# A change to a kernel

A Trainium2 kernel in Tile. Each change is traced through the code before it is run; then its result is given, and at the end why.

## The inputs

From the reference program:

~~~python
D_MODEL = 1024
BATCH = 1
SEQ = 256
DEPTH = 2
DEC_BATCH = 8
DEC_SEQ = 4
PAST_LEN = 2048
PAGE_SIZE = 128
N_MIXERS = 2
N_GDN_LAYERS = (DEPTH + 1) // 2
N_SSM_LAYERS = DEPTH // 2
CONV_WIDTH = 4
EPS = 1e-6
GDN_QK_HEADS = 8
GDN_V_HEADS = 16
GDN_HEAD_DIM = 128
GDN_QK_DIM = GDN_QK_HEADS * GDN_HEAD_DIM
GDN_V_DIM = GDN_V_HEADS * GDN_HEAD_DIM
GDN_CONV_DIM = 2 * GDN_QK_DIM + GDN_V_DIM
GDN_PROJ = GDN_CONV_DIM + GDN_V_DIM + 2 * GDN_V_HEADS
GDN_CHUNK = 64
SSM_D_INNER = 2 * D_MODEL
SSM_HEAD_DIM = 64
SSM_HEADS = SSM_D_INNER // SSM_HEAD_DIM
SSM_GROUPS = 4
SSM_STATE = 128
SSM_CONV_DIM = SSM_D_INNER + 2 * SSM_GROUPS * SSM_STATE
SSM_PROJ = SSM_D_INNER + SSM_CONV_DIM + SSM_HEADS
SSM_CHUNK = 64
FFN_HIDDEN = ((-(-8 * D_MODEL // 3) + 255) // 256) * 256
kernel_name = "hybrid_gdn_ssd_adaln_decode_step"
~~~

The reference program's inputs, by name, type and shape:

~~~text
x_prompt: float32 [1, 256, 1024]
x_sample: float32 [8, 4, 1024]
c_prompt: float32 [1, 1024]
c_sample: float32 [8, 1024]
state_gdn: float32 [1, 8, 16, 128, 128]
state_gdn_conv: float32 [1, 8, 3, 4096]
state_ssm: float32 [1, 8, 32, 64, 128]
state_ssm_conv: float32 [1, 8, 3, 3072]
w_mod: float32 [2, 1024, 6144]
b_mod: float32 [2, 6144]
norm_mix: float32 [2, 1024]
norm_ffn: float32 [2, 1024]
norm_final: float32 [1024]
gdn_w_in: float32 [1, 1024, 6176]
gdn_conv_w: float32 [1, 4, 4096]
gdn_a_log: float32 [1, 16]
gdn_dt_bias: float32 [1, 16]
gdn_norm: float32 [1, 128]
gdn_w_out: float32 [1, 2048, 1024]
ssm_w_in: float32 [1, 1024, 5152]
ssm_conv_w: float32 [1, 4, 3072]
ssm_conv_b: float32 [1, 3072]
ssm_a_log: float32 [1, 32]
ssm_dt_bias: float32 [1, 32]
ssm_d: float32 [1, 32]
ssm_norm: float32 [1, 2048]
ssm_w_out: float32 [1, 2048, 1024]
ffn_w_gate_up: float32 [2, 1024, 5632]
ffn_w_down: float32 [2, 2816, 1024]
~~~

## The kernel

This version passes the check below. Parts that the changes do not touch are left out, as marked.

~~~python
from contextlib import ExitStack
import concourse.bass as bass
import concourse.tile as tile
from concourse import mybir
from concourse._compat import with_exitstack
F32 = mybir.dt.float32
F32R = mybir.dt.float32r
I32 = mybir.dt.int32
AF = mybir.ActivationFunctionType
ALU = mybir.AluOpType
ADD, SUB, MUL, MIN, MAX = ALU.add, ALU.subtract, ALU.mult, ALU.min, ALU.max
P = 128
NP_ = 256
NS = 32
NT = NP_ + NS
NB = 8
DM = 1024
KD = DM // P
# ... lines 19 to 22 left out
def tile_hybrid_step(ctx: ExitStack, tc: tile.TileContext, I, O, dbg=None, stop=None):
    nc = tc.nc
    V, S, G, T, SY = nc.vector, nc.scalar, nc.gpsimd, nc.tensor, nc.sync
# ... lines 26 to 28 left out
    const = ctx.enter_context(tc.tile_pool(name="const", bufs=1))
# ... lines 30 to 32 left out
    pss = ctx.enter_context(tc.tile_pool(name="pss", bufs=1, space=bass.MemoryType.PSUM))
    dram = ctx.enter_context(tc.tile_pool(name="dram", bufs=1, space=bass.MemoryType.DRAM))
    def pm(shape, name, tag="f"):
        t = psm.tile([P, 512], F32, tag=tag, name=name)
        n = 1
        for s in shape[1:]:
            n *= s
        v = t[:shape[0], :n]
        if len(shape) == 3:
            v = v.rearrange("p (a b) -> p a b", a=shape[1])
        elif len(shape) == 4:
            v = v.rearrange("p (a b c) -> p a b c", a=shape[1], b=shape[2])
        return v
    def mm(out, lhsT, rhs, start=True, stop=True):
        T.matmul(out, lhsT=lhsT, rhs=rhs, start=start, stop=stop)
    def stt(out, a, s, b, o0, o1):
        V.scalar_tensor_tensor(out=out, in0=a, scalar=s, in1=b, op0=o0, op1=o1)
    def tt(out, a, b, op):
        V.tensor_tensor(out=out, in0=a, in1=b, op=op)
    def ts(out, a, s1, s2, o0, o1=ALU.bypass):
        V.tensor_scalar(out=out, in0=a, scalar1=s1, scalar2=s2, op0=o0, op1=o1)
    def act(out, a, f, bias=0.0, scale=1.0, accum=None):
        if accum is None:
            S.activation(out=out, in_=a, func=f, bias=bias, scale=scale)
        else:
            S.activation(out=out, in_=a, func=f, bias=bias, scale=scale, accum_out=accum)
    def cp(out, a):
        S.activation(out=out, in_=a, func=AF.Copy)
    ident = const.tile([P, P], F32, name="ident")
    ones = const.tile([P, P], F32, name="ones")
    triU = const.tile([P, P], F32, name="triU")
    mKQ = const.tile([P, 2, P], F32, name="mKQ")
    mS = const.tile([P, 2, P], F32, name="mS")
    lstS = const.tile([P, P], F32, name="lstS")
    strict32 = const.tile([P, 32], F32, name="strict32")
    eps = const.tile([P, 1], F32, name="eps")
    def sel(ap, pattern, base, cm, op=ALU.is_ge, fill=0.0):
        G.affine_select(out=ap, in_=ap, pattern=pattern, compare_op=op, fill=fill, base=base,
                        channel_multiplier=cm)
# ... lines 72 to 87 left out
    lastS = const.tile([P, P], F32, name="lastS")
# ... lines 89 to 94 left out
    hh = const.tile([P, KD, NT], F32R, name="hh")
    hl = const.tile([P, KD, NT], F32R, name="hl")
    vT = [const.tile([P, P], F32, name=f"vT{i}") for i in range(4)]
    csT = const.tile([P, KD, 32], F32, name="csT")
    with tc.tile_pool(name="boot", bufs=1) as bp:
# ... lines 100 to 107 left out
        xt = []
# ... lines 109 to 129 left out
        for i, (t, n) in enumerate(xt):
            for g in range(2):
                px = pm([P, 4, P], "px")
# ... lines 133 to 143 left out
    nwssm = vT[3][:, 0:16]
# ... lines 145 to 147 left out
    def raw_tile(name):
        return wp.tile([P, 1024], F32, tag="raw", name=name, bufs=4)
    def sqt(name):
        return wp.tile([P, NT], F32, tag="sq", name=name, bufs=3)
    def mod_steps(l, s, m):
# ... lines 153 to 163 left out
        pt = pm([P, 2, P], "pt")
# ... lines 165 to 178 left out
    def fill(n=1):
        while n > 0 and todo:
            try:
                next(todo[0])
                n -= 1
            except StopIteration:
                todo.pop(0)
# ... lines 186 to 188 left out
    class Norm:
        def add(self, k):
            if k == 0:
                self.ss = pm([P, NT], "ss", "m")
            sq = sqt("sq")
# ... lines 194 to 216 left out
    def residual(k, ps, gt):
        stt(x[:, k, 0:NP_], ps[:, 0:NP_], gt[:, k, 0:1], x[:, k, 0:NP_], MUL, ADD)
        u = wp.tile([P, NS], F32, tag="ru", name="ru", bufs=2)
        tt(u.rearrange("p (b t) -> p b t", t=4), ps[:, NP_:NT].rearrange("p (b t) -> p b t", t=4),
           gt[:, k, 1:9].unsqueeze(2).to_broadcast([P, NB, 4]), MUL)
        tt(x[:, k, NP_:NT], x[:, k, NP_:NT], u, ADD)
    def dense_chunk(ps, W, c0, k0, nk, nK, xh, xl):
        r = raw_tile("rw")
        n = nk * 256
        SY.dma_start(r[:, :n].rearrange("p (k c) -> p k c", c=256),
                     W[k0 * P:(k0 + nk) * P, c0:c0 + 256].rearrange("(k p) c -> p k c", p=P))
# ... lines 228 to 230 left out
        tt(wl[:, :n], r[:, :n], wh[:, :n].bitcast(F32), SUB)
        for m in range(2):
            for k in range(nk):
                o = k * 256 + m * P
                kk = k0 + k
                mm(ps[m], wh[:, o:o + P], xh[:, kk, :], start=(kk == 0), stop=False)
                mm(ps[m], wl[:, o:o + P], xh[:, kk, :], start=False, stop=False)
                mm(ps[m], wh[:, o:o + P], xl[:, kk, :], start=False, stop=(kk == nK - 1))
            yield
    def dense_g(ps, W, c0, nK, xh, xl):
        ps.extend(psd.tile([P, NT], F32, tag="d", name="pd") for _ in range(2))
        for k0 in range(0, nK, 4):
            yield from dense_chunk(ps, W, c0, k0, min(4, nK - k0), nK, xh, xl)
    def dense(W, c0, nK, xh, xl):
        ps = []
        for _ in dense_g(ps, W, c0, nK, xh, xl):
            pass
        return ps
    def weave(*work):
        work = [(g, n) for g, n in work if g is not None]
        top = max(n for _, n in work)
        done = [0] * len(work)
        for i in range(1, top + 1):
            for w, (g, n) in enumerate(work):
                while done[w] * top < i * n:
                    done[w] += 1
                    next(g, None)
# ... lines 258 to 263 stand in the diff
    def dense32(W, c0, xh, xl):
        ps = psd.tile([P, NT], F32, tag="d", name="pd")
        r = raw_tile("rw32")
        rv = r[:, :KD * 32].rearrange("p (k c) -> p k c", c=32)
        SY.dma_start(rv, W[:, c0:c0 + 32].rearrange("(k p) c -> p k c", p=P))
        wh = wp.tile([P, 1024], F32R, tag="wh", name="wh32", bufs=2)
        wl = wp.tile([P, 1024], F32R, tag="wl", name="wl32", bufs=2)
        G.memset(wh.bitcast(F32), 0.0)
        G.memset(wl.bitcast(F32), 0.0)
        whv = wh.rearrange("p (k c) -> p k c", c=P)
        wlv = wl.rearrange("p (k c) -> p k c", c=P)
        cp(whv[:, :, 0:32], rv)
        tt(wlv[:, :, 0:32], rv, whv[:, :, 0:32].bitcast(F32), SUB)
        for k in range(KD):
            mm(ps, whv[:, k, :], xh[:, k, :], start=(k == 0), stop=False)
            mm(ps, wlv[:, k, :], xh[:, k, :], start=False, stop=False)
            mm(ps, whv[:, k, :], xl[:, k, :], start=False, stop=(k == KD - 1))
        return ps
    def newton_rsqrt(sp, out, a, n, nm):
        y = sp.tile([P, n], F32, tag=nm + "y", name="ny")
        u = sp.tile([P, n], F32, tag=nm + "u", name="nu")
        ts(y.bitcast(I32), a.bitcast(I32), -0.5, 1597463007.0, MUL, ADD)
        for it in range(3):
            tt(u, y, y, MUL)
            stt(u, u, -0.5, a, MUL, MUL)
            stt(out if it == 2 else y, u, 1.5, y, ADD, MUL)
    def softplus(sp, y, n, nm):
        m = sp.tile([P, n], F32, tag=nm + "m", name="spm")
        e = sp.tile([P, n], F32, tag=nm + "e", name="spe")
        q = sp.tile([P, n], F32, tag=nm + "q", name="spq")
        p = sp.tile([P, n], F32, tag=nm + "p", name="spp")
        ts(m, y, 0.0, None, MAX)
        stt(e, y, -1.0, y, MUL, MIN)
        act(e, e, AF.Exp)
        ts(q, e, 2.0, None, ADD)
        V.reciprocal(out=q, in_=q)
        tt(e, e, q, MUL)
        tt(q, e, e, MUL)
        ts(p, q, 1.0 / 17.0, None, MUL)
        for k in range(7, 0, -1):
            stt(p, p, 1.0 / (2 * k + 1), q, ADD, MUL)
        stt(p, p, 1.0, e, ADD, MUL)
        stt(y, p, 2.0, m, MUL, ADD)
# ... lines 307 to 310 left out
    class Conv:
# ... lines 312 to 315 left out
        def group(self, g):
            sp = self.sp
            ht = sp.tile([24, 512], F32, tag="ht", name="ht", bufs=1)
# ... lines 319 to 325 left out
        def block(self, ps, c):
            sp, cw = self.sp, self.cw
# ... lines 328 to 355 left out
        def silu(a, out_p, out_s, split=False):
            src = a[:, 0:256]
            act(out_p, src.rearrange("p (c t) -> p c t", c=2) if split else src, AF.Silu)
            act(out_s.rearrange("p (b t) -> p b t", t=4), smp(a), AF.Silu)
# ... lines 360 to 366 left out
        for h2 in range(2):
# ... lines 368 to 376 left out
    def gdn(gt1, nrm):
        W = I["gdn_w_in"][0]
        gst = ExitStack()
        gp = gst.enter_context(tc.tile_pool(name="gp", bufs=1))
        sp = gst.enter_context(tc.tile_pool(name="gsp", bufs=2))
        pj = gst.enter_context(tc.tile_pool(name="gpj", bufs=16))
        pjt = lambda dt, n: pj.tile([P, 576], dt, tag="pj", name=n)
        dtb = gp.tile([P, 16], F32, name="dtb")
        nea = gp.tile([P, 16], F32, name="nea")
# ... lines 386 to 389 left out
        p0s = ExitStack()
        p0 = p0s.enter_context(tc.tile_pool(name="gp0", bufs=1))
# ... lines 392 to 415 left out
        pcu = pm([16, 256], "pcu")
        for c in range(2):
            mm(pcu[:, c * P:(c + 1) * P], g[:, c, :], triU)
        cumT = p0.tile([16, 256], F32, name="cumT")
        cp(cumT, pcu)
        pca = pm([4, P], "pca")
        mm(pca, gA, mS[:, 1, :])
        cumST = p0.tile([4, P], F32, name="cumST")
        cp(cumST, pca)
        cumd = dram.tile([16, 256], F32, name="cumd")
        cumq = dram.tile([4, 32, 32], F32, name="cumq")
        cumsd = dram.tile([4, P], F32, name="cumsd")
# ... lines 428 to 432 left out
        pcx = pm([P, 3, 16], "pcx")
# ... lines 434 to 437 left out
        cum = gp.tile([P, 2, 16], F32, name="cum")
# ... lines 439 to 441 left out
        cumA = gp.tile([P, 4], F32, name="cumA")
# ... lines 443 to 450 left out
        cbs = gp.tile([P, 4, P], F32, name="cbs")
        SY.dma_start(cbs, cumsd[:].partition_broadcast(P))
        plast = pm([P, 2, 16], "plast")
# ... lines 454 to 465 left out
        ss = gp.tile([P, 2, 18], F32, name="ssq")
# ... lines 467 to 479 left out
        cv = Conv(sp, cwg, I["state_gdn_conv"][0], 32, O[3][0, 0], O[7][0], False)
# ... lines 481 to 483 left out
        def z_pair(j):
            r, q = j // 4, j % 4
            ps = []
            yield from dense_g(ps, W, 4096 + j * 256, KD, hh, hl)
            zs = sp.tile([P, 2, 256], F32, tag="zs", name="zs", bufs=4)
            for e in range(2):
                act(zs[:, e, :], ps[e][:, 0:NP_], AF.Silu)
                act(zsm[:, r, e, q, :], ps[e][:, NP_:NT], AF.Silu)
            zss[j] = zs
            yield
# ... lines 494 to 523 left out
        def s0_products(r, kms):
            for xx in range(2):
                G.tensor_copy(kms[xx].rearrange("p (b y) -> p b y", y=132)[:, :, 0:128].rearrange(
                    "p b (q t) -> p b q t", q=4)[:, :, :, 0:4],
                    kqs[:, r, xx].rearrange("p q (b t) -> p b q t", t=4))
            pa = pss.tile([P, 2, 256], F32, tag="s", name="spa")
            for b in range(NB):
                s0 = raw_tile("s0")
                SY.dma_start(s0.rearrange("p (h v) -> p h v", h=8),
                             I["state_gdn"][0, b, 8 * r:8 * r + 8].rearrange("h k v -> k h v"))
                for xx in range(2):
                    for q in range(4):
                        mm(pa[32 * q:32 * q + 32, xx, :],
                           kms[xx][:, b * P + 32 * q:b * P + 32 * q + 32], s0[:, 256 * q:256 * q + 256],
                           start=(b == 0 and xx == 0), stop=(b == NB - 1 and xx == 1))
                yield
            cp(KSQ[:, r].rearrange("p x e v -> p x (e v)"), pa)
        with tc.tile_pool(name="gp1", bufs=1) as p1:
            Kt = p1.tile([P, 2, 8, P], F32, name="Kt")
            ksr = p1.tile([P, 8, NS], F32, name="ksr")
            D = p1.tile([P, 32, 32], F32, name="D")
# ... lines 545 to 602 left out
            for jj in range(31):
                n, w = 31 - jj, jj + 1
                tm = p1.tile([P, 256], F32, tag="ftm", name="ftm")
                tv = tm[:, 0:n * w].rearrange("p (i c) -> p i c", c=w)
# ... lines 607 to 611 left out
            kms = [p1.tile([P, 1056], F32, name=f"kms{xx}") for xx in range(2)]
# ... lines 613 to 627 left out
        p2 = gst.enter_context(tc.tile_pool(name="gp2", bufs=2))
        ogt = {}
        def c1(n):
            return p2.tile([P, 2, P], F32, tag="c1", name=n, bufs=3)
        def fac(n):
            return p2.tile([P, 2, 2, P], F32, tag=n, name=n)
# ... lines 634 to 639 left out
        def pre(j):
# ... lines 641 to 644 left out
            cb = p2.tile([P, 2, 2, P], F32, tag="cb", name="cb", bufs=1)
# ... lines 646 to 652 left out
            for c in range(2):
# ... lines 654 to 662 left out
                pt = pm([P, P], "pkt2")
# ... lines 664 to 686 left out
        def scan(j):
            vt, zs = vts.pop(j), zss.pop(j)
            PP, U, Kd = pres.pop(j)
            hs_ = lambda a, c, e: a[:, c, 2 * j + e:2 * j + e + 1]
# ... lines 691 to 753 left out
        def sample(r):
# ... lines 755 to 759 left out
            cb = cbs[:, 2 * r:2 * r + 2, :]
# ... lines 761 to 785 left out
            t2 = c1("ss")
# ... lines 787 to 789 left out
            tt(epA[:, r], t2, p, SUB)
            po = apply_n([cb[:, e, :] for e in range(2)], epA[:, r])
            yield
            tt(qo, po, qo, ADD)
            oss = p2.tile([P, 2], F32, tag="soss", name="soss")
            for e in range(2):
                act(junk, qo[:, e, :], AF.Square, accum=oss[:, e:e + 1])
            ts(oss, oss, rq2[:, 16 + r:17 + r], 1.0 / P, MUL, MUL)
            ts(oss, oss, EPS, None, ADD)
            rr = p2.tile([P, 2], F32, tag="srr", name="srr")
            newton_rsqrt(p2, rr, oss, 2, "n2")
            ts(rr, rr, rq[:, 16 + r:17 + r], None, MUL)
            pO = pm([P, 2, P], "spO")
            for e in range(2):
                ts(qo[:, e, :], qo[:, e, :], rr[:, e:e + 1], None, MUL)
                T.transpose(pO[:, e, :], qo[:, e, :], ident)
            yield
            zv = zsm[:, r].rearrange("p e q t -> p (e q t)")
            stt(zv, pO.rearrange("p e t -> p (e t)"), nwg, zv, MUL, MUL)
            yield
        def sample_out(r, qs):
            for q in qs:
                oh, ol = ogt[4 * r + q]
                og = zsm[:, r, :, q, :]
                cp(oh[:, :, NP_:NT], og)
                tt(ol[:, :, NP_:NT], og, oh[:, :, NP_:NT].bitcast(F32), SUB)
# ... lines 816 to 835 stand in the diff
                 (seq(v_pair(4), z_pair(4), mods(4)), 16),
# ... lines 837 to 845 stand in the diff
        if dbg is not None and "ogh" in dbg:
            for j in range(8):
                SY.dma_start(dbg["ogh"][:, 2 * j:2 * j + 2], ogt[j][0].bitcast(F32))
                SY.dma_start(dbg["ogl"][:, 2 * j:2 * j + 2], ogt[j][1].bitcast(F32))
        flush()
        run(proj)
        gst.close()
    def ffn(l, gt2, nrm, late):
        fst = ExitStack()
        fp = fst.enter_context(tc.tile_pool(name=f"ffn{l}", bufs=1))
        ah = fp.tile([P, KF, NT], F32R, name="ah")
        al = fp.tile([P, KF, NT], F32R, name="al")
        W, WD = I["ffn_w_gate_up"][l], I["ffn_w_down"][l]
        work = late(fst)
        for p_ in range(KF // 2):
            pg = dense(W, p_ * 256, KD, hh, hl)
            gs = []
            for m in range(2):
                t = fp.tile([P, NT], F32, tag="gs", name="gs", bufs=4)
                act(t, pg[m], AF.Silu)
                gs.append(t)
            pu = dense(W, FFN + p_ * 256, KD, hh, hl)
            for m in range(2):
                k = 2 * p_ + m
# ... lines 870 to 872 left out
                tt(al[:, k, :], t, ah[:, k, :].bitcast(F32), SUB)
            fill(2)
            for _ in range(2):
                next(work, None)
        flush()
        for _ in work:
            pass
        for _ in out_proj(WD, KF, ah, al, gt2, nrm):
            pass
        fst.close()
# ... lines 883 to 890 left out
    def late_gdn(fst):
        lp = fst.enter_context(tc.tile_pool(name="lateg", bufs=1))
# ... lines 893 to 897 left out
        for h2 in range(2):
# ... lines 899 to 901 left out
            pattern(lp, pk.rearrange("p a b -> p (a b)"), [KB[v][:, 512 * h2:512 * h2 + 512] for v in range(2)],
                    [(cK[:, v:v + 1], mK[:, v:v + 1]) for v in range(2)], 512, "lk")
        ddA = lp.tile([P, 4, P], F32, name="ddA")
        for i in range(4):
            ts(ddA[:, i, :], epA[:, i // 2, i % 2, :], bteA[:, i:i + 1], None, MUL)
        DB = lp.tile([P, 2, 4, 256], F32R, name="DB")
        for q in range(4):
            pd = pm([P, 512], "ld")
            mm(pd, selB[:, q, :], ddA.rearrange("p a b -> p (a b)"))
# ... lines 911 to 913 left out
        for b in range(NB):
            bq, v = b // 2, b % 2
            s = slice(32 * bq, 32 * bq + 32)
            for r in range(2):
                s0 = lp.tile([P, 1024], F32, tag="st", name="s0u", bufs=4)
                s0v = s0.rearrange("p (h v) -> p h v", h=8)
                SY.dma_start(s0v, I["state_gdn"][0, b, 8 * r:8 * r + 8].rearrange("h k v -> k h v"))
                for q2 in range(2):
                    pu = pm([P, 4, P], "lu")
                    for i in range(2):
                        q = 2 * q2 + i
                        mm(pu[:, 2 * i:2 * i + 2, :].rearrange("p e v -> p (e v)"),
                           KB[v][s, (4 * r + q) * P:(4 * r + q + 1) * P], DB[s, r, q, :])
                    for i in range(4):
                        h = 4 * q2 + i
                        stt(s0v[:, h, :], s0v[:, h, :], elS[:, 2 * r + h % 2, h // 2, b:b + 1], pu[:, i, :], MUL, ADD)
                SY.dma_start(O[6][0, b, 8 * r:8 * r + 8].rearrange("h k v -> k h v"), s0v)
                yield
    def ssm(gt1, nrm):
        W = I["ssm_w_in"][0]
        gst = ExitStack()
        gp = gst.enter_context(tc.tile_pool(name="sp0", bufs=1))
        yh = gp.tile([P, 16, NT], F32R, name="yh")
        yl = gp.tile([P, 16, NT], F32R, name="yl")
        dtb = gp.tile([P, 32], F32, name="sdtb")
# ... lines 939 to 1184 stand in the diff
            pass
        gst.close()
    def late_ssm(fst):
        lp = fst.enter_context(tc.tile_pool(name="lates", bufs=1))
        bB = lp.tile([P, 4, P], F32, name="bB")
        G.tensor_copy(bB.rearrange("p j (b s t) -> p (j b) s t", s=4, t=4),
                      BCs[:, 0].rearrange("p q (b t) -> p (q b) t", t=4).unsqueeze(2).to_broadcast([P, 32, 4, 4]))
        pk = pm([P, 4, P], "lb")
        for i in range(4):
            T.transpose(pk[:, i, :], bB[:, i, :], ident)
        BB = lp.tile([P, 4, 2, P], F32R, name="BB")
        pattern(lp, pk.rearrange("p a b -> p (a b)"), [BB[:, :, v, :] for v in range(2)],
                [(cK[:, v:v + 1], mK[:, v:v + 1]) for v in range(2)], 512, "lb",
                lambda a: a.rearrange("p (g n) -> p g n", g=4))
        XB = lp.tile([P, 4, 512], F32R, name="XB")
        for g in range(4):
            xB = lp.tile([P, 4, P], F32, tag="xB", name="xB", bufs=2)
            for s_ in range(4):
                G.tensor_copy(xB.rearrange("p k (b s t) -> p k b s t", s=4, t=4)[:, :, :, s_, :],
                              xsA[:, :, g, :].rearrange("p k (b t) -> p k b t", t=4))
            px = pm([P, 8, 64], "lx")
            for k in range(4):
                T.transpose(px[:, 2 * k:2 * k + 2, :].rearrange("p a b -> p (a b)"), xB[:, k, :], ident)
            xw = lp.tile([P, 8, 64], F32, tag="xw", name="xw", bufs=2)
            tt(xw, px, dtwB[:, 8 * g:8 * g + 8].unsqueeze(2).to_broadcast([P, 8, 64]), MUL)
            pattern(lp, xw.rearrange("p a b -> p (a b)"), [XB[:, g, :]], [(cD, pat[:, 1:2])], 512, "lx")
        yield
        for bq in range(4):
            s = slice(32 * bq, 32 * bq + 32)
            for h2 in range(2):
                hv = []
                for v in range(2):
                    t = lp.tile([P, 1024], F32, tag="st", name="h0u", bufs=4).rearrange("p (k n) -> p k n", k=8)
                    SY.dma_start(t, I["state_ssm"][0, 2 * bq + v, 16 * h2:16 * h2 + 16].rearrange(
                        "(k e) p n -> (e p) k n", e=2))
                    hv.append(t)
                for k2 in range(4):
                    pu = pm([P, 2, 2, P], "lsu")
                    for i in range(2):
                        k = 2 * k2 + i
                        g, pp = 2 * h2 + k // 4, k % 4
                        mm(pu[:, i].rearrange("p v n -> p (v n)"), XB[s, g, pp * P:(pp + 1) * P],
                           BB[s, g].rearrange("p v n -> p (v n)"))
                    for i in range(2):
                        k = 2 * k2 + i
                        g, pp = 2 * h2 + k // 4, k % 4
# ... lines 1231 to 1250 left out
    c2 = ctx.enter_context(tc.tile_pool(name="const2", bufs=1))
# ... lines 1252 to 1260 left out
    with tc.tile_pool(name="boot2", bufs=1) as bp:
# ... lines 1262 to 1278 left out
    xsA = c2.tile([P, 4, 4, NS], F32, name="xsA")
    dtwB = c2.tile([P, 32], F32, name="dtwB")
    elP = c2.tile([P, 4, 32], F32, name="elP")
    BCs = c2.tile([P, 2, 4, NS], F32, name="BCs")
# ... lines 1283 to 1304 left out
    with tc.tile_pool(name="fin", bufs=1) as fp:
# ... lines 1306 to 1309 left out
        for i, n in enumerate((P, P, NS)):
            yt = fp.tile([P, DM], F32, name="yt", tag="yt", bufs=3)
            for g in range(2):
                p_ = pm([P, 4, P], "py")
# ... lines 1314 to 1327 left out
def kernel(**inputs):
# ... lines 1329 to 1334 left out
    arrays, I, O = {}, {}, []
    for name in _INS:
        a = _np.ascontiguousarray(inputs[name])
        arrays[f"in_{name}_dram"] = a
        I[name] = nc.dram_tensor(f"in_{name}_dram", a.shape, _mybir.dt.from_np(a.dtype), kind="ExternalInput").ap()
    for i, shape in enumerate(_OUTS):
        O.append(nc.dram_tensor(f"out_{i}_dram", shape, _mybir.dt.float32, kind="ExternalOutput").ap())
# ... lines 1342 to 1345 left out
~~~

## The check

Each version is built for the chip and then run in the instruction-level simulator with its race detector on. The run must end, and the outputs must be finite and agree with the reference within bounds. A version can fail by a data race, a semaphore race, a deadlock, NaN or inf, wrong values, a read of memory that it has not written, or a refusal by the build. The simulator fills memory that was never written with NaN and refuses most reads of bytes that still belong to an earlier tile. Tile gives a tile its slot at its first write; tiles of one tag take their slots in the order in which the code first writes them, while other ready work may be reordered; a deadlock over slots is found when the kernel is built.

## Change 1, to the kernel above

~~~diff
--- before.py
+++ after.py
@@ -258,6 +258,14 @@
         for g, _ in work:
             for _ in g:
                 pass
+    def take(g, n):
+        for _ in range(n):
+            next(g, None)
+            yield
+    def mods(n):
+        for _ in range(n):
+            fill(1)
+            yield
     def chain_gens(*gens):
         for g in gens:
             yield from g
@@ -816,20 +824,12 @@
             yield
         def seq(*g):
             return chain_gens(*g)
-        def mods(n):
-            for _ in range(n):
-                fill(1)
-                yield
         class OV:
             def __init__(self, i):
                 self.i = i
             def __getitem__(self, k):
                 return ogt[k[1] // 2][self.i][:, k[1] % 2, :]
         proj = out_proj(I["gdn_w_out"][0], 16, OV(0), OV(1), gt1, nrm)
-        def some(g, n):
-            for _ in range(n):
-                next(g)
-                yield
         run = lambda g: [None for _ in g]
         run(pre(0))
         fills = [(seq(v_pair(2), mods(8), v_pair(3)), 22),
@@ -837,9 +837,9 @@
                  (seq(v_pair(5), z_pair(5), mods(4)), 16),
                  (seq(v_pair(6), mods(2), z_pair(6)), 14),
                  (seq(sample(0), v_pair(7), mods(2), sample_out(0, range(4))), 21),
-                 (seq(z_pair(7), some(proj, 8), mods(4)), 17),
+                 (seq(z_pair(7), take(proj, 8), mods(4)), 17),
                  (seq(sample(1), mods(4), sample_out(1, range(2))), 14),
-                 (seq(some(proj, 4), mods(8), sample_out(1, range(2, 3))), 13)]
+                 (seq(take(proj, 4), mods(8), sample_out(1, range(2, 3))), 13)]
         for j in range(8):
             weave((scan(j), 14), (pre(j + 1) if j < 7 else None, 13), fills[j])
         run(sample_out(1, range(3, 4)))
@@ -939,246 +939,291 @@
         nea = gp.tile([P, 32], F32, name="snea")
         SY.dma_start(dtb, I["ssm_dt_bias"][0].partition_broadcast(P))
         SY.dma_start(nea, I["ssm_a_log"][0].partition_broadcast(P))
-        act(nea, nea, AF.Exp)
-        ts(nea, nea, -1.0, None, MUL)
         Dp = gp.tile([P, 16], F32, name="Dp")
         for e in range(2):
             SY.dma_start(Dp[64 * e:64 * e + 64],
                          I["ssm_d"][0].rearrange("(k e) -> e k", e=2)[e].partition_broadcast(64))
-        p0s = ExitStack()
-        p0 = p0s.enter_context(tc.tile_pool(name="ssp0", bufs=1))
-        pdt = dense32(W, 5120, hh, hl)
-        dtT = p0.tile([32, 512], F32, name="dtT")
-        cp(dtT[:, 0:NP_], pdt[0:32, 0:NP_])
-        cp(dtT[:, 256:384].rearrange("p (q t) -> p q t", q=4),
-           pdt[0:32, NP_:NT].unsqueeze(1).to_broadcast([32, 4, NS]))
-        cp(dtT[:, 384:512].rearrange("p (b s t) -> p b s t", s=4, t=4),
-           pdt[0:32, NP_:NT].rearrange("p (b t) -> p b t", t=4).unsqueeze(2).to_broadcast([32, NB, 4, 4]))
-        ptd = pm([P, 4, 32], "ptd")
-        for i in range(4):
-            T.transpose(ptd[:, i, :], dtT[:, i * P:(i + 1) * P], ident[:32, :32])
+        BC = gp.tile([P, 8, NP_], F32, name="BC")
+        Bt = gp.tile([P, 2, 4, P], F32, name="Bt")
+        zsA = gp.tile([P, 4, 4, NS], F32, name="zsA")
         dt = gp.tile([P, 4, 32], F32, name="dt")
-        tt(dt, ptd, dtb.unsqueeze(1).to_broadcast([P, 4, 32]), ADD)
-        softplus(p0, dt.rearrange("p a b -> p (a b)"), 128, "ss")
         la = gp.tile([P, 4, 32], F32, name="la")
-        tt(la, dt, nea.unsqueeze(1).to_broadcast([P, 4, 32]), MUL)
         laA = gp.tile([P, 8], F32, name="laA")
         dtA = gp.tile([P, 8], F32, name="dtA")
-        for q in range(4):
-            s = slice(32 * q, 32 * q + 32)
-            V.tensor_copy(laA[s], la[s, 2, 8 * q:8 * q + 8])
-            V.tensor_copy(dtA[s], dt[s, 2, 8 * q:8 * q + 8])
-        pcu = pm([32, 256], "spcu")
-        for c in range(2):
-            mm(pcu[:, c * P:(c + 1) * P], la[:, c, :], triU)
-        cumT = p0.tile([32, 256], F32, name="scumT")
-        cp(cumT, pcu)
-        pca = pm([8, P], "spca")
-        mm(pca, laA, mS[:, 1, :])
-        cumST = p0.tile([8, P], F32, name="scumST")
-        cp(cumST, pca)
-        els = p0.tile([8, 32], F32, name="els")
-        act(els, cumST[:, 3:P:4], AF.Exp)
+        cum = gp.tile([P, 2, 32], F32, name="scum")
+        cumA = gp.tile([P, 8], F32, name="scumA")
+        te = gp.tile([P, 2, 32], F32, name="te")
+        c01 = gp.tile([P, 32], F32, name="c01")
+        EyS = gp.tile([P, 4, P], F32, name="EyS")
+        yoff = gp.tile([P, 4, 4, NS], F32, name="yoff")
+        cbs = gp.tile([P, 8, P], F32, name="scbs")
+        sp = gst.enter_context(tc.tile_pool(name="sp1", bufs=2))
         cumd = dram.tile([32, 256], F32, name="scumd")
         cumsd = dram.tile([8, P], F32, name="scumsd")
         eld = dram.tile([8, 32], F32, name="eld")
-        SY.dma_start(cumd, cumT)
-        SY.dma_start(cumsd, cumST)
-        SY.dma_start(eld, els)
-        for e in range(2):
-            SY.dma_start(elP[64 * e:64 * e + 64],
-                         eld.rearrange("(k e) x -> e k x", e=2)[e].partition_broadcast(64))
-        pcx = pm([P, 4, 32], "spcx")
-        for c in range(2):
-            T.transpose(pcx[:, c, :], cumT[:, c * P:(c + 1) * P], ident[:32, :32])
-        T.transpose(pcx[:, 2, 0:8], cumST, ident[:8, :8])
-        mm(pcx[:, 3, :], lstS, la[:, 3, :])
-        cum = gp.tile([P, 2, 32], F32, name="scum")
-        V.tensor_copy(cum, pcx[:, 0:2, :])
-        cumA = gp.tile([P, 8], F32, name="scumA")
-        V.tensor_copy(cumA, pcx[:, 2, 0:8])
-        act(dtwB, pcx[:, 3, :], AF.Exp)
-        tt(dtwB, dtwB, dt[:, 3, :], MUL)
-        ecA = gp.tile([P, 8], F32, name="ecA")
-        act(ecA, cumA, AF.Exp)
-        plast = pm([P, 2, 32], "splast")
-        mm(plast.rearrange("p c h -> p (c h)"), lastS, cum.rearrange("p c h -> p (c h)"))
-        te = gp.tile([P, 2, 32], F32, name="te")
-        tt(te, plast, cum, SUB)
-        nb01 = gp.tile([P, 32], F32, name="nb01")
-        V.tensor_copy(nb01, te[:, 0, :])
-        tt(te[:, 0, :], te[:, 0, :], plast[:, 1, :], ADD)
-        act(te, te, AF.Exp)
-        p0s.close()
-        sps = ExitStack()
-        sp = sps.enter_context(tc.tile_pool(name="sp1", bufs=2))
+        f2 = lambda a: a.rearrange("p a b -> p (a b)")
+        f3 = lambda a: a.rearrange("p a b c -> p (a b c)")
+        def half_tile(name):
+            return sp.tile([P, 4 * 384], F32, tag="sD", name=name)
+        def decays():
+            act(nea, nea, AF.Exp)
+            ts(nea, nea, -1.0, None, MUL)
+            pdt = dense32(W, 5120, hh, hl)
+            base, at_ = half_tile("dt0"), [0]
+            class Carve:
+                @staticmethod
+                def tile(shape, dtype=F32, tag=None, name=None):
+                    o = at_[0]
+                    at_[0] += shape[1]
+                    return base[0:shape[0], o:o + shape[1]]
+            dtT = Carve.tile([32, 512])
+            cp(dtT[:, 0:NP_], pdt[0:32, 0:NP_])
+            cp(dtT[:, 256:384].rearrange("p (q t) -> p q t", q=4),
+               pdt[0:32, NP_:NT].unsqueeze(1).to_broadcast([32, 4, NS]))
+            cp(dtT[:, 384:512].rearrange("p (b s t) -> p b s t", s=4, t=4),
+               pdt[0:32, NP_:NT].rearrange("p (b t) -> p b t", t=4).unsqueeze(2).to_broadcast([32, NB, 4, 4]))
+            yield
+            ptd = pm([P, 4, 32], "ptd", "m")
+            for i in range(4):
+                T.transpose(ptd[:, i, :], dtT[:, i * P:(i + 1) * P], ident[:32, :32])
+            tt(dt, ptd, dtb.unsqueeze(1).to_broadcast([P, 4, 32]), ADD)
+            softplus(Carve, f2(dt), 128, "ss")
+            tt(la, dt, nea.unsqueeze(1).to_broadcast([P, 4, 32]), MUL)
+            for q in range(4):
+                s = slice(32 * q, 32 * q + 32)
+                V.tensor_copy(laA[s], la[s, 2, 8 * q:8 * q + 8])
+                V.tensor_copy(dtA[s], dt[s, 2, 8 * q:8 * q + 8])
+            yield
+            pcu = pm([32, 256], "spcu", "m")
+            for c in range(2):
+                mm(pcu[:, c * P:(c + 1) * P], la[:, c, :], triU)
+            cumT = Carve.tile([32, 256])
+            cp(cumT, pcu)
+            SY.dma_start(cumd, cumT)
+            pca = pm([8, P], "spca", "m")
+            mm(pca, laA, mS[:, 1, :])
+            cumST = Carve.tile([8, P])
+            cp(cumST, pca)
+            SY.dma_start(cumsd, cumST)
+            els = Carve.tile([8, 32])
+            act(els, cumST[:, 3:P:4], AF.Exp)
+            SY.dma_start(eld, els)
+            yield
+            for e in range(2):
+                SY.dma_start(elP[64 * e:64 * e + 64],
+                             eld.rearrange("(k e) x -> e k x", e=2)[e].partition_broadcast(64))
+                SY.dma_start(EyS[64 * e:64 * e + 64],
+                             cumsd.rearrange("(k e) x -> e k x", e=2)[e].partition_broadcast(64))
+            SY.dma_start(cbs, cumsd[:].partition_broadcast(P))
+            pcx = pm([P, 4, 32], "spcx", "m")
+            for c in range(2):
+                T.transpose(pcx[:, c, :], cumT[:, c * P:(c + 1) * P], ident[:32, :32])
+            T.transpose(pcx[:, 2, 0:8], cumST, ident[:8, :8])
+            mm(pcx[:, 3, :], lstS, la[:, 3, :])
+            V.tensor_copy(cum, pcx[:, 0:2, :])
+            V.tensor_copy(cumA, pcx[:, 2, 0:8])
+            act(dtwB, pcx[:, 3, :], AF.Exp)
+            tt(dtwB, dtwB, dt[:, 3, :], MUL)
+            yield
+            plast = pm([P, 2, 32], "splast", "m")
+            mm(f2(plast), lastS, f2(cum))
+            tt(te, plast, cum, SUB)
+            ts(c01, te[:, 0, :], -1.0, None, MUL)
+            tt(te[:, 0, :], te[:, 0, :], plast[:, 1, :], ADD)
+            act(te, te, AF.Exp)
+            yield
+            for i in range(8):
+                ts(cbs[:, i, :], cbs[:, i, :], cumA[:, i:i + 1], 0.0, SUB, MIN)
+            act(cbs, cbs, AF.Exp)
+            act(EyS, EyS, AF.Exp)
+            yield
         cv = Conv(sp, cws, I["state_ssm_conv"][0], 24, O[5][0, 0], O[9][0], True)
-        BC = gp.tile([P, 8, NP_], F32, name="BC")
-        Bt = gp.tile([P, 2, 4, P], F32, name="Bt")
-        for p_ in range(4):
-            ps = dense(W, 4096 + p_ * 256, KD, hh, hl)
+        def bc_pair(p_):
+            ps = []
+            yield from dense_g(ps, W, 4096 + p_ * 256, KD, hh, hl)
             for m in range(2):
                 k = 2 * p_ + m
                 at = cv.block(ps[m], 16 + k)
                 Conv.silu(at, BC[:, k, :], BCs[:, k // 4, k % 4, :])
+                yield
             if p_ < 2:
                 pb = pm([P, 2, 2, P], "pbt")
                 for m in range(2):
                     for c in range(2):
                         T.transpose(pb[:, c, m, :], BC[:, 2 * p_ + m, c * P:(c + 1) * P], ident)
                 V.tensor_copy(Bt[:, :, 2 * p_:2 * p_ + 2, :], pb)
-        zsA = gp.tile([P, 4, 4, NS], F32, name="zsA")
-        for g in range(4):
-            xf = sp.tile([P, 4, NP_], F32, tag="xf", name="xf")
-            zf = sp.tile([P, 4, NP_], F32, tag="zf", name="zf")
-            xt = sp.tile([P, 2, 4, P], F32, tag="xt", name="xt")
-            for h2 in range(2):
-                ps = dense(W, 2048 + (4 * g + 2 * h2) * P, KD, hh, hl)
-                px = pm([P, 2, 2, P], "pxt")
-                for m in range(2):
-                    pp = 2 * h2 + m
-                    at = cv.block(ps[m], 4 * g + pp)
-                    Conv.silu(at, xf[:, pp, :], xsA[:, pp, g, :])
-                    for c in range(2):
-                        T.transpose(px[:, c, m, :], xf[:, pp, c * P:(c + 1) * P], ident)
-                hs_ = 8 * g + 4 * h2
+                yield
+        xfs, zfs, xts, Ds = {}, {}, {}, {}
+        def x_pair(g, h2):
+            if h2 == 0:
+                xfs[g] = sp.tile([P, 4, NP_], F32, tag="xf", name="xf")
+                xts[g] = sp.tile([P, 2, 4, P], F32, tag="xt", name="xt")
+            xf, xt = xfs[g], xts[g]
+            ps = []
+            yield from dense_g(ps, W, 2048 + (4 * g + 2 * h2) * P, KD, hh, hl)
+            for m in range(2):
+                pp = 2 * h2 + m
+                at = cv.block(ps[m], 4 * g + pp)
+                Conv.silu(at, xf[:, pp, :], xsA[:, pp, g, :])
+                yield
+            px = pm([P, 2, 2, P], "pxt")
+            for m in range(2):
                 for c in range(2):
-                    tt(xt[:, c, 2 * h2:2 * h2 + 2, :].rearrange("p k (e y) -> p (k e) y", e=2),
-                       px[:, c].rearrange("p k (e y) -> p (k e) y", e=2),
-                       dt[:, c, hs_:hs_ + 4].unsqueeze(2).to_broadcast([P, 4, 64]), MUL)
-                fill(1)
-            for h2 in range(2):
-                ps = dense(W, (4 * g + 2 * h2) * P, KD, hh, hl)
-                for m in range(2):
-                    pp = 2 * h2 + m
-                    act(zf[:, pp, :], ps[m][:, 0:NP_], AF.Silu)
-                    act(zsA[:, pp, g, :], ps[m][:, NP_:NT], AF.Silu)
-                fill(1)
-            CBm = sp.tile([P, 3, P], F32, tag="CBm", name="CBm")
-            pcb = pm([P, 3, P], "pcb")
-            mm(pcb[:, 0:2, :].rearrange("p a b -> p (a b)"), BC[:, g, 0:P], BC[:, 4 + g, :])
+                    T.transpose(px[:, c, m, :], xf[:, 2 * h2 + m, c * P:(c + 1) * P], ident)
+            hs_ = 8 * g + 4 * h2
+            for c in range(2):
+                tt(xt[:, c, 2 * h2:2 * h2 + 2, :].rearrange("p k (e y) -> p (k e) y", e=2),
+                   px[:, c].rearrange("p k (e y) -> p (k e) y", e=2),
+                   dt[:, c, hs_:hs_ + 4].unsqueeze(2).to_broadcast([P, 4, 64]), MUL)
+            yield
+        def z_pair(g, h2):
+            ps = []
+            yield from dense_g(ps, W, (4 * g + 2 * h2) * P, KD, hh, hl)
+            zf = sp.tile([P, 2, NP_], F32, tag="zf", name="zf", bufs=3)
+            for m in range(2):
+                act(zf[:, m, :], ps[m][:, 0:NP_], AF.Silu)
+                act(zsA[:, 2 * h2 + m, g, :], ps[m][:, NP_:NT], AF.Silu)
+            zfs[g, h2] = zf
+            yield
+        def prep(g, hf):
+            D = half_tile("D").rearrange("p (h x) -> p h x", h=4)
+            for p2 in range(2):
+                h0 = 8 * g + 4 * hf + 2 * p2
+                cb = sp.tile([P, 2, NP_], F32, tag="scb", name="scb")
+                SY.dma_start(cb, cumd[h0:h0 + 2, :].partition_broadcast(P))
+                for e in range(2):
+                    h, d = h0 + e, D[:, 2 * p2 + e, :]
+                    for i, (c, b_) in enumerate(((0, cum[:, 0, h:h + 1]), (1, c01[:, h:h + 1]), (1, cum[:, 1, h:h + 1]))):
+                        act(d[:, i * P:(i + 1) * P], cb[:, e, c * P:(c + 1) * P], AF.Relu, bias=b_, scale=-1.0)
+            yield
+            act(D, D, AF.Exp, scale=-1.0)
+            Ds[g, hf] = D
+            yield
+        def core(g):
+            xf, xt = xfs.pop(g), xts.pop(g)
+            CBm = sp.tile([P, 3, P], F32, tag="CBm", name="CBm", bufs=1)
+            pcb = pm([P, 3, P], "pcb", "m")
+            mm(f2(pcb[:, 0:2, :]), BC[:, g, 0:P], BC[:, 4 + g, :])
             mm(pcb[:, 2, :], BC[:, g, P:NP_], BC[:, 4 + g, P:NP_])
+            yield
             tt(CBm[:, 0:3:2, :], pcb[:, 0:3:2, :], triU.unsqueeze(1).to_broadcast([P, 2, P]), MUL)
             V.tensor_copy(CBm[:, 1, :], pcb[:, 1, :])
-            CBf = CBm.rearrange("p a b -> p (a b)")
             pn = None
             for pp in range(4):
-                cb = sp.tile([P, 2, NP_], F32, tag="scb", name="scb")
-                SY.dma_start(cb, cumd[8 * g + 2 * pp:8 * g + 2 * pp + 2, :].partition_broadcast(P))
-                D = sp.tile([P, 2, 384], F32, tag="sD", name="sDm", bufs=3)
-                for e in range(2):
-                    h = 8 * g + 2 * pp + e
-                    act(D[:, e, 0:P], cb[:, e, 0:P], AF.Relu, bias=cum[:, 0, h:h + 1], scale=-1.0)
-                    act(D[:, e, 2 * P:], cb[:, e, P:2 * P], AF.Relu, bias=cum[:, 1, h:h + 1], scale=-1.0)
-                    act(D[:, e, P:2 * P], cb[:, e, P:2 * P], AF.Exp, bias=nb01[:, h:h + 1])
-                Dd = D.rearrange("p e (c i) -> p e c i", c=3)[:, :, 0:3:2, :]
-                act(Dd, Dd, AF.Exp, scale=-1.0)
-                tt(D, D, CBf.unsqueeze(1).to_broadcast([P, 2, 384]), MUL)
-                py = pm([P, NP_], "py")
+                D = Ds[g, pp // 2][:, 2 * (pp % 2):2 * (pp % 2) + 2, :]
+                tt(D, D, f2(CBm).unsqueeze(1).to_broadcast([P, 2, 384]), MUL)
+                py = pm([P, NP_], "py", "m")
                 for e in range(2):
                     s = slice(64 * e, 64 * e + 64)
                     mm(py[s, :], xt[:, 0, pp, s], D[:, e, 0:256], stop=False)
                 for e in range(2):
                     s = slice(64 * e, 64 * e + 64)
                     mm(py[s, P:], xt[:, 1, pp, s], D[:, e, 256:384], start=False)
+                yield
                 blk = 4 * g + pp
                 stt(xf[:, pp, :], xf[:, pp, :], Dp[:, blk:blk + 1], py, MUL, ADD)
-                tt(xf[:, pp, :], xf[:, pp, :], zf[:, pp, :], MUL)
+                tt(xf[:, pp, :], xf[:, pp, :], zfs[g, pp // 2][:, pp % 2, :], MUL)
                 sq = sqt("ssq")
                 act(sq[:, 0:NP_], xf[:, pp, :], AF.Square)
                 if pp == 0:
-                    pn = pm([P, NP_], "spn")
+                    pn = pm([P, NP_], "spn", "m")
                 mm(pn, ones, sq[:, 0:NP_], start=(pp == 0), stop=(pp == 3))
+                yield
+            xv = xt.rearrange("p c k (e y) -> p c (k e) y", e=2)
+            for c in range(2):
+                tt(xv[:, c], xv[:, c], te[:, c, 8 * g:8 * g + 8].unsqueeze(2).to_broadcast([P, 8, 64]), MUL)
             r = sp.tile([P, NP_], F32, tag="srs", name="srs", bufs=1)
             act(r, pn, AF.Ln, bias=eps, scale=1.0 / 512)
             act(r, r, AF.Exp, scale=-0.5)
+            pst = pm([P, 4, P], "pst", "m")
+            for pp in range(4):
+                for c in range(2):
+                    mm(pst[:, pp, :], xt[:, c, pp, :], Bt[:, c, g, :], start=(c == 0), stop=(c == 1))
+                yield
+            so = sp.tile([P, 4, P], F32, tag="so", name="so", bufs=1)
+            cp(so, pst)
+            SY.dma_start(O[4][0, 0, 8 * g:8 * g + 8].rearrange("(k e) p n -> (e p) k n", e=2), so)
             for pp in range(4):
                 blk = 4 * g + pp
                 stt(xf[:, pp, :], xf[:, pp, :], nwssm[:, blk:blk + 1], r, MUL, MUL)
                 cp(yh[:, blk, 0:NP_], xf[:, pp, :])
                 tt(yl[:, blk, 0:NP_], xf[:, pp, :], yh[:, blk, 0:NP_].bitcast(F32), SUB)
-            xv = xt.rearrange("p c k (e y) -> p c (k e) y", e=2)
-            for c in range(2):
-                tt(xv[:, c], xv[:, c], te[:, c, 8 * g:8 * g + 8].unsqueeze(2).to_broadcast([P, 8, 64]), MUL)
-            pst = pm([P, 4, P], "pst")
+                yield
+        def s0_products():
+            for b in range(NB):
+                pyo = None
+                for h2 in range(2):
+                    h0 = raw_tile("h0")
+                    SY.dma_start(h0.rearrange("p (k n) -> p k n", k=8),
+                                 I["state_ssm"][0, b, 16 * h2:16 * h2 + 16].rearrange("(k e) p n -> (e p) k n", e=2))
+                    if h2 == 0:
+                        pyo = pss.tile([P, 16, 4], F32, tag="s", name="pyo")
+                    for gi in range(2):
+                        g = 2 * h2 + gi
+                        pt = pm([P, 4, P], "pht")
+                        for k in range(4):
+                            o = (4 * gi + k) * P
+                            T.transpose(pt[:, k, :], h0[:, o:o + P], ident)
+                        ht = sp.tile([P, 512], F32, tag="hT", name="hT")
+                        if gi == 0:
+                            cp(ht, f2(pt))
+                        else:
+                            V.tensor_copy(ht, f2(pt))
+                        for k in range(4):
+                            mm(pyo[:, 4 * g + k, :], ht[:, k * P:(k + 1) * P], BCs[:, 1, g, 4 * b:4 * b + 4])
+                        yield
+                tv = lambda a: a[:, :, :, 4 * b:4 * b + 4]
+                tt(tv(yoff), pyo.rearrange("p (g k) t -> p k g t", k=4),
+                   tv(EyS.rearrange("p k (g t) -> p k g t", g=4)), MUL)
+        kg = lambda a: a.rearrange("p (g k) -> p k g", k=4).unsqueeze(3).to_broadcast([P, 4, 4, NS])
+        def sample():
+            pcb = pm([P, P], "apcb")
+            mm(pcb, f2(BCs[:, 0]), f2(BCs[:, 1]))
+            CBA = sp.tile([P, P], F32, tag="CBA", name="CBA", bufs=1)
+            tt(CBA, pcb, mS[:, 1, :], MUL)
+            for i in range(8):
+                stt(cbs[:, i, :], cbs[:, i, :], dtA[:, i:i + 1], CBA, MUL, MUL)
+            pxa = pm([P, 4, P], "pxa")
             for pp in range(4):
-                for c in range(2):
-                    mm(pst[:, pp, :], xt[:, c, pp, :], Bt[:, c, g, :], start=(c == 0), stop=(c == 1))
-            so = sp.tile([P, 4, P], F32, tag="so", name="so", bufs=1)
-            cp(so, pst)
-            SY.dma_start(O[4][0, 0, 8 * g:8 * g + 8].rearrange("(k e) p n -> (e p) k n", e=2), so)
-        f2 = lambda a: a.rearrange("p a b -> p (a b)")
-        sps.close()
-        s2 = gst.enter_context(tc.tile_pool(name="sp2", bufs=1))
-        pcb = pm([P, P], "apcb")
-        mm(pcb, f2(BCs[:, 0]), f2(BCs[:, 1]))
-        CBA = s2.tile([P, P], F32, name="CBA")
-        tt(CBA, pcb, mS[:, 1, :], MUL)
-        cbs = s2.tile([P, 8, P], F32, name="scbs")
-        SY.dma_start(cbs, cumsd[:].partition_broadcast(P))
-        for i in range(8):
-            ts(cbs[:, i, :], cbs[:, i, :], cumA[:, i:i + 1], 0.0, SUB, MIN)
-        act(cbs, cbs, AF.Exp)
-        for i in range(8):
-            stt(cbs[:, i, :], cbs[:, i, :], dtA[:, i:i + 1], CBA, MUL, MUL)
-        pxa = pm([P, 4, P], "pxa")
-        for pp in range(4):
-            T.transpose(pxa[:, pp, :], f2(xsA[:, pp]), ident)
-        xtA = s2.tile([P, 512], F32, name="xtA")
-        cp(xtA, f2(pxa))
-        kms = s2.tile([P, 1056], F32, name="skms")
-        G.memset(kms, 0.0)
-        G.tensor_copy(kms.rearrange("p (b y) -> p b y", y=132)[:, :, 0:128].rearrange(
-            "p b (q t) -> p b q t", q=4)[:, :, :, 0:4], BCs[:, 1].rearrange("p q (b t) -> p b q t", t=4))
-        pyo = pss.tile([P, 512], F32, tag="s", name="pyo")
-        for b in range(NB):
-            for h2 in range(2):
-                h0 = raw_tile("h0")
-                SY.dma_start(h0.rearrange("p (k n) -> p k n", k=8),
-                             I["state_ssm"][0, b, 16 * h2:16 * h2 + 16].rearrange("(k e) p n -> (e p) k n", e=2))
-                for gi in range(2):
-                    g = 2 * h2 + gi
-                    pt = pm([P, 4, P], "pht")
-                    for k in range(4):
-                        o = (4 * gi + k) * P
-                        T.transpose(pt[:, k, :], h0[:, o:o + P], ident)
-                    ht = s2.tile([P, 512], F32, tag="hT", name="hT", bufs=3)
-                    if gi == 0:
-                        cp(ht, f2(pt))
-                    else:
-                        V.tensor_copy(ht, f2(pt))
-                    mm(pyo[32 * g:32 * g + 32, :], kms[:, b * P + 32 * g:b * P + 32 * g + 32], ht,
-                       start=(b == 0), stop=(b == NB - 1))
-        py = pm([P, 512], "apy")
-        for i in range(8):
-            mm(py[:, 64 * i:64 * i + 64], cbs[:, i, :], xtA[:, 64 * i:64 * i + 64])
-        yA = s2.tile([P, 512], F32, name="yA")
-        tt(yA.rearrange("p (h y) -> p h y", h=8), pyo.rearrange("p (h y) -> p h y", h=8),
-           ecA.unsqueeze(2).to_broadcast([P, 8, 64]), MUL)
-        tt(yA, yA, py, ADD)
-        pyT = pm([P, 4, P], "pyT")
-        for pp in range(4):
-            T.transpose(pyT[:, pp, :], yA[:, pp * P:(pp + 1) * P], ident)
-        y1 = s2.tile([P, 4, 4, NS], F32, name="y1s")
-        kg = lambda a: a.rearrange("p (g k) -> p k g", k=4).unsqueeze(3).to_broadcast([P, 4, 4, NS])
-        y1f = y1.rearrange("p k g t -> p (k g t)")
-        tt(y1, xsA, kg(Dp), MUL)
-        tt(y1f, y1f, f2(pyT), ADD)
-        tt(y1f, y1f, zsA.rearrange("p k g t -> p (k g t)"), MUL)
-        sq = s2.tile([P, 4, P], F32, name="sqs")
-        act(f2(sq), y1f, AF.Square)
-        pn = pm([P, P], "apn")
-        for pp in range(4):
-            mm(pn, ones, sq[:, pp, :], start=(pp == 0), stop=(pp == 3))
-        r = s2.tile([P, P], F32, name="ars")
-        act(r, pn, AF.Ln, bias=eps, scale=1.0 / 512)
-        act(r, r, AF.Exp, scale=-0.5)
-        tt(y1, y1, kg(nwssm), MUL)
-        y1k = y1.rearrange("p k g t -> p k (g t)")
-        tt(y1k, y1k, r.unsqueeze(1).to_broadcast([P, 4, P]), MUL)
-        yv = lambda a: a[:, :, NP_:NT].rearrange("p (g k) t -> p k g t", k=4)
-        cp(yv(yh), y1)
-        tt(yv(yl), y1, yv(yh).bitcast(F32), SUB)
+                T.transpose(pxa[:, pp, :], f2(xsA[:, pp]), ident)
+            xtA = sp.tile([P, 512], F32, tag="hT", name="xtA")
+            cp(xtA, f2(pxa))
+            yield
+            y1 = yoff
+            tt(xsD := sp.tile([P, 4, 4, NS], F32, tag="so", name="xsD", bufs=1), xsA, kg(Dp), MUL)
+            tt(f3(y1), f3(y1), f3(xsD), ADD)
+            py = pm([P, 4, P], "apy")
+            for i in range(8):
+                pp, e = i // 2, i % 2
+                mm(py[64 * e:64 * e + 64, pp, :], xtA[:, 64 * i:64 * i + 64], cbs[:, i, :])
+            yield
+            tt(f3(y1), f3(y1), f2(py), ADD)
+            tt(f3(y1), f3(y1), f3(zsA), MUL)
+            sq = sp.tile([P, 4, P], F32, tag="hT", name="sqs")
+            act(f2(sq), f3(y1), AF.Square)
+            pn = pm([P, P], "apn")
+            for pp in range(4):
+                mm(pn, ones, sq[:, pp, :], start=(pp == 0), stop=(pp == 3))
+            yield
+            r = sqt("ars")[:, 0:P]
+            act(r, pn, AF.Ln, bias=eps, scale=1.0 / 512)
+            act(r, r, AF.Exp, scale=-0.5)
+            tt(y1, y1, kg(nwssm), MUL)
+            y1k = y1.rearrange("p k g t -> p k (g t)")
+            tt(y1k, y1k, r.unsqueeze(1).to_broadcast([P, 4, P]), MUL)
+            yv = lambda a: a[:, :, NP_:NT].rearrange("p (g k) t -> p k g t", k=4)
+            cp(yv(yh), y1)
+            tt(yv(yl), y1, yv(yh).bitcast(F32), SUB)
+            yield
+        s0 = s0_products()
+        seq = chain_gens
+        weave((decays(), 6), (seq(*[bc_pair(p_) for p_ in range(4)]), 26))
+        weave((seq(x_pair(0, 0), x_pair(0, 1), z_pair(0, 0)), 19), (seq(prep(0, 0), prep(0, 1)), 4), (mods(8), 8))
+        for g in range(3):
+            weave((core(g), 17),
+                  (seq(z_pair(g, 1), x_pair(g + 1, 0), x_pair(g + 1, 1), z_pair(g + 1, 0)), 24),
+                  (seq(prep(g + 1, 0), prep(g + 1, 1)), 4), (take(s0, 8), 8), (mods(8), 8))
+        weave((core(3), 17), (seq(z_pair(3, 1), take(s0, 9), sample()), 18))
         dump("yh", yh.bitcast(F32)); dump("yl", yl.bitcast(F32))
         flush()
         for _ in out_proj(I["ssm_w_out"][0], 16, yh, yl, gt1, nrm):
~~~

### Trace

1. Diff, in order.
 - `take` and `mods` move to the outer scope. In `gdn`, `some` becomes `take`, which uses `next(g, None)`.
 - `ssm` gets its long-lived tiles up front in `gp`: `BC`, `Bt`, `zsA`, `dt`, `cum`, `c01`, `EyS`, `yoff`, `cbs`. Pool `sp1` (bufs 2) now lives until `gst.close()`.
 - The decay preamble becomes `decays()`: scratch carved from one `sD` tile, PSUM tag "m", DRAM tiles `cumd`, `cumsd`, `eld`.
 - The B/C, x and z projections become `bc_pair`, `x_pair`, `z_pair`. `zf` is now a half tile, bufs 3.
 - `prep` builds half-group decay tiles in tag `sD`. `core` consumes them, PSUM tag "m".
 - `s0_products` uses tag "s" for `pyo` [P,16,4] and tag `hT`. `sample` works transposed and reuses `hT`, `so` and `sq`.
 - Five `weave` calls drive it all.

2. Carve bounds. `half_tile` has 4*384 = 1536 columns. Taken: `dtT` 512, softplus m, e, q, p 4*128 = 512 (1024), `cumT` 256 (1280), `cumST` 128 (1408), `els` 32 (1440). That fits without overlap. The call `sp.tile([P, n], F32, tag=..., name=...)` matches the signature of `Carve.tile`. Each part is written before it is read: `cp(dtT...)` fills 0:256, 256:384 and 384:512 before the four transposes.

3. Yield counts. `dense_g` with nK=8 makes 2 chunks * 2 = 4 yields. `bc_pair` gives 7, 7, 6, 6 = 26. `decays` gives 6. `x_pair` gives 4+2+1 = 7 and `z_pair` 5, so 7+7+5 = 19 and 5+7+7+5 = 24. `core` gives 1+8+4+4 = 17. All match. `weave` also drains its generators at the end, so `dt`, `cum`, `c01`, `te`, `EyS` and both halves of `BCs` are written before the second weave.

4. Can `core(g)` look up `zfs[g, 1]` before it exists? In the g loop top = 24. `z_pair(g, 1)` sets the entry on its 5th next, at i=5. `core` reads it on its 7th next, and 6*24 = 144 < 17i first holds at i=9. In the last weave top = 18, and 6*18 = 108 < 17i gives i=7 against i=5. The key is always there.

5. Does tag `sD` with two slots lock up? `dt0` takes slot 0, D(0,0) slot 1, D(0,1) slot 0 after `dt0`. In the g=0 weave `prep(1, 0)` comes at i=1, while `core(0)` has emitted only its CB matmuls, so D(1,0)'s first Relu must wait for D(0,0). D(0,0) is freed by the `tt(D, D, ...)` and `py` matmuls of pp 0 and 1. Those need `CBm`, `xt[0]`, `zfs[0, 0]`, a `sq` slot and PSUM "m", none of which comes from `prep(1, ·)`. The blocked `prep` holds only two `scb` slots, and `core` has no use of `scb`. Other ready work may be scheduled past a waiting first write, so no cycle forms. D(1,1) waits likewise on pp 2 and 3, which need `zfs[0, 1]`, whose slot is the free second of three.

6. PSUM tag "m". `pm` passes no `bufs`, so both tags of `psm` get the same count. The former code held `spn` while allocating the next `py`, both in "f", so that count is at least 2. Now the order is pcb, py0, pn, py1, py2, py3, pst. With two slots pn keeps one while the py tiles pass through the other; pst then follows py3. `decays` uses its "m" tiles in turn. The loop closes even at the minimum.

7. Other rotations. `zf`: live are (g,0), (g,1), (g+1,0); the fourth, (g+1,1), reuses (g,0) once `core(g)` is emitted. `xf` and `xt` keep g and g+1 in two slots. `so`, bufs 1: `core(3)` writes it on its 14th next, 13*18 = 234 < 17i, i=14; `xsD` comes on the 16th next of the other sequence. `hT`: `xtA` and `sqs` follow the state tiles and each ends in matmuls already able to run.

8. `s0_products`. 8*2*2 = 32 yields. The three g weaves take 24, then `take(s0, 9)` makes the 33rd next, which emits the last `tt(tv(yoff), ...)` for b=7. So `yoff` is full before `sample` reads it. `pyo` is one slot: b+1's first matmul waits for b's `tt`. Every matmul there has start and stop set on its own 4 columns; the Trainium skill's PSUM page says a first matmul clears bits, not data, so finished columns stay valid.

9. Values of the state term. `pt[:, k, :]` is state block 4g+k as [n, (e p)], and `ht`^T times `BCs[:, 1, g, 4b:4b+4]` gives [(e p), t] in column 4g+k. `cumST[i, (q t)]` is the sum of head 8q+i. The broadcast "(k e) x -> e k x" puts head 8g+2k+e at `EyS[(e p), k, (g t)]`. Both views use k, g, t order; they agree.

10. Values of the intra term. Before, out[x, p] = sum over s of cbs[s,x]*xtA[s,p]. Now `xtA` is stationary and `cbs[:, i, :]` moves, giving out[p, x] at rows 64e, block pp = i//2. `xtA` columns 64i are (pp, e). The masked, dt-weighted product is unchanged. Halves e=0 and e=1 lie in different quadrants, with no accumulation to lose.

11. Does the cross-chunk decay keep its sign? Before: exp(cum1 + plast0 - cum0). Now `c01` = -(plast0 - cum0), Relu(-cb + c01), then exp(-·) = exp(min(0, same)). With A negative the exponent never exceeds 0. `c01` is taken before `te[:, 0, :]` is modified. Equal.

12. Operands. `tt(tv(yoff), pyo..., tv(EyS...))` has three free dims and one PSUM input; `tt(yv(yl), ...)` has that rank too. Gpsimd touches no PSUM. The `xsD :=` argument is valid Python. The `te` scaling of `xt` follows the four pp's matmuls in emission, a write after read that dependency tracking orders.

13. Space. `sp1` changes: `sD` +3072, `zf` -2048, `CBm` -1536, `hT` +4096, `CBA` +512; `gp` gains 8192 for `EyS`, `yoff`, `cbs`. About 12 KiB more; the full total cannot be formed, since the Conv and const lines are left out. `gdn`, with 16 `pj` tiles (36864 bytes) and several extra pools, looks like the larger phase.

14. Weighing. The riskiest new access is D(g+1,0)'s first write before the reads of D(g,0) are emitted; step 5 finds the freeing instructions independent of it. The unseen space total and Conv tags are what remains. No printed line leads to a failure, so the forecast is a pass.

Verdict before the run: it passes the check (chance of passing: 77 in 100).

### Result

The version passed the check.

## Why change 1 passed

A near version read memory that it had not written, or went out of bounds:

~~~text
RuntimeError: Attempt to read data for sbuf tensor yoff_8130 (id: 1114) accessed memory that's potentially conflicting with
  - kB_5551 (line 893, id: 808)
~~~

From that version to this one:

~~~diff
--- before.py
+++ after.py
@@ -1224,5 +1224,5 @@
                   (seq(z_pair(g, 1), x_pair(g + 1, 0), x_pair(g + 1, 1), z_pair(g + 1, 0)), 24),
                   (seq(prep(g + 1, 0), prep(g + 1, 1)), 4), (take(s0, 8), 8), (mods(8), 8))
-        weave((core(3), 17), (seq(z_pair(3, 1), take(s0, 8), sample()), 17))
+        weave((core(3), 17), (seq(z_pair(3, 1), take(s0, 9), sample()), 18))
         dump("yh", yh.bitcast(F32)); dump("yl", yl.bitcast(F32))
         flush()
~~~

The place most easily broken is the last write into `yoff`, a multiply of `pyo` by `EyS`. In `s0_products` the `tt(tv(yoff), pyo..., ...)` for batch b stands after that batch's four yields, so it is emitted only by the following `next`. Eight batches give 8*2*2 = 32 yields, and the b=7 `tt` needs a 33rd `next`. The three g weaves each run `take(s0, 8)`, 24 in all. `take(s0, 9)` in the last weave brings 33, and it stands before `sample()` in one sequence, so all 32 token columns are written before `tt(f3(y1), f3(y1), f3(xsD), ADD)` reads `yoff` through `y1 = yoff`.

The near version has `take(s0, 8)` there, 32 in all. The generator stays suspended at its last yield, columns 28:32 of each (k, g) block of `yoff` are never written, and nothing drains `s0` itself: `weave` drains only the `take` wrapper. The message fits: a read of `yoff` meets bytes of `kB`, an earlier tile. That the reader is the `xsD` add is likely, since the message names no instruction. The deciding rule comes from the code: Python emits what follows a yield only on the next `next`. On a chip, not run, those columns would carry stale bytes into the sampled outputs.

The trace in hindsight. Step 8 decided it: 32 yields, 24 taken in the g weaves, and the 33rd `next` emits the b=7 `tt`. The near version fails on exactly that count. One false step: step 1 says "Five `weave` calls drive it all"; the code prints four call sites, and with the loop over three g they execute six times. Nothing later rests on it. The recounts in steps 2, 3, 4, 7 and 13 agree with the code. Step 6 infers the PSUM slot count because the `psm` pool line is left out, and step 13 leans on a guess that `gdn` is the larger phase. The pass settles the doubts over build-time slot deadlock and space.

To carry over. When a loop becomes a generator advanced by fixed counts, check whether work follows the last yield; it needs one more `next` than there are yields, before any reader of what that work writes.
